# A change to a kernel

A Trainium2 kernel in raw Bass. Each change is traced through the code before it is run; then its result is given, and at the end why.

## The inputs

From the reference program:

~~~python
D_MODEL = 1024
BATCH = 1
SEQ = 256
DEPTH = 1
D_MIX = D_MODEL
D_POOL = D_MIX // 2
D_ATTN = D_MIX - D_POOL
POOL_WINDOWS = (2, 4, 8, 16)
N_POOL_GROUPS = len(POOL_WINDOWS)
POOL_GROUP_DIM = D_POOL // N_POOL_GROUPS
HEAD_DIM = 64
N_HEADS = D_ATTN // HEAD_DIM
DILATION_PAIRS = ((128, 1), (512, 4), (2048, 16))
Q_BLOCK = 128
D_PROJ_IN = D_POOL + 3 * D_ATTN
D_FF = 2816
N_MOD = 9
EPS = 1e-6
DEPTH_2 = 2
N_MIXERS = 2
N_HEADS_2 = D_MODEL // HEAD_DIM
MIX_WIDTH = N_HEADS_2 * HEAD_DIM
N_KV_A = max(1, N_HEADS_2 // 8)
N_KV_B = max(1, N_HEADS_2 // 4)
WINDOW = 128
MOBA_BLOCK = 256
MOBA_TOPK = 3
MOBA_Q_CHUNK = 16
ROPE_THETA = 10000.0
NORM_EPS = 1e-5
NEG = -1e30
N_LAYERS_A = (DEPTH_2 + 1) // 2
N_LAYERS_B = DEPTH_2 // 2
IN_A = 2 * MIX_WIDTH + 2 * N_KV_A * HEAD_DIM
IN_B = 2 * MIX_WIDTH + 2 * N_KV_B * HEAD_DIM
_drawn_inputs = setup_inputs
def setup_inputs(seed=0):
    out = dict(first_inputs(seed))
    for name, value in second_inputs(seed + 1).items():
        if name != "x":
            out[name + "_2"] = value
    return out
def setup_inputs(seed=0):
    import zlib
    import numpy as np
    out = dict(_drawn_inputs(seed))
    spreads = {}
    factors = {'b_ada': 2.69,
     'g_ffn1': 7.367,
     'g_mix': 4.872,
     'pool_scale': 5.284,
     'g_ffn2': 7.279,
     'norm_g_2': 8.0,
     'sinks_a_2': 5.317,
     'final_g_2': 2.943}
    for name, (base, spread) in spreads.items():
        noise = np.random.default_rng([zlib.crc32(name.encode()), seed]).standard_normal(out[name].shape)
        drawn = base * np.exp(spread * noise) if base else spread * noise
        out[name] = jnp.asarray(drawn.astype(out[name].dtype))
    for name, factor in factors.items():
        out[name] = (out[name] * factor).astype(out[name].dtype)
    return out
~~~

## The kernel

This version passes the check below. Parts that the changes do not touch are left out, as marked.

~~~python
from contextlib import ExitStack
import numpy as np
import concourse.bass as bass
from concourse import mybir
F32 = mybir.dt.float32
F32R = mybir.dt.float32r
ALU = mybir.AluOpType
ACT = mybir.ActivationFunctionType
AX_X = mybir.AxisListType.X
P = 128
S = 256
D = 1024
DC = D // P
F = 2816
UC = 256
UNIT = DC * UC
FB = F // UC
# ... lines 18 to 22 left out
MOD_UNITS = 9 * D // UC
MOD_START = 2 * D // UC
# ... lines 25 to 51 left out
MIX_NORM = {"pool": 1, "window": 4, "causal": 5}
def mixer_plan():
    u, p, r, h, g, y, z = 3 * FB, 0, 0, 0, 0, 0, 0
    mods = MOD_START
    plans = {}
    for name in ("pool", "window", "causal"):
# ... lines 58 to 66 stand in the diff
            for i in range(1, 4):
                order += [f"Q{i}", f"TPV{i - 1}", "ROTQ", f"Z{i}", f"SC{i}"]
            order += ["OUTA", "TPV3", "OUTB", "OUT1", "OUT2", "OUT3"]
        for what in order:
# ... lines 71 to 73 left out
            if kind in ("U", "K", "V", "KV", "Q", "Z", "W"):
                st.update(job=True, p=p, first=p == first_job)
# ... lines 76 to 86 left out
            elif kind in ("ROTK", "ROTQ"):
# ... lines 88 to 92 left out
            elif kind == "MOD":
                st["h"] = h
                mods = i + 2
            elif kind == "TPV":
# ... lines 97 to 99 left out
            elif kind in ("OUTA", "OUTB", "OUT"):
                st["u"] = u
                st["first_y"] = first_y
                if kind != "OUTA":
# ... lines 104 to 107 left out
        for st, after in zip(steps, steps[1:]):
            st["next"] = after
        if name == "pool":
            u += 3 * FB
        plans[name] = steps
# ... lines 113 to 127 stand in the diff
def build(nc, x, c, w_ada, b_ada, g_ffn1, w1_gate, w1_up, w1_down, g_mix, w_in, w_pool, pool_scale, w_out,
          g_ffn2, w2_gate, w2_up, w2_down, g_final, norm_g_2, w_in_a_2, sinks_a_2, w_in_b_2, w_out_2,
          final_g_2, shape_consts, out):
    with ExitStack() as ctx:
        def sb(name, shape, dt=F32):
            return ctx.enter_context(nc.sbuf_tensor(name, shape, dt))
        def sem(name):
            return ctx.enter_context(nc.semaphore(name))
        raw = sb("raw", [P, NS, UNIT])
# ... lines 137 to 143 stand in the diff
        sq = sb("sq", [P, 4, S])
        tn = sb("tn", [P, 4, S])
        std = sb("std", [P, S])
        rstd = sb("rstd", [P, S])
        xo = sb("xo", [P, 2, D])
# ... lines 149 to 169 left out
        gainT = sb("gainT", [P, 60])
        cT = sb("cT", [P, DC])
        mod = sb("mod", [P, 72])
# ... lines 173 to 179 stand in the diff
        nm = sb("nm", [P, 4, 2])
        den = sb("den", [P, 4, 2])
        esink = sb("esink", [P, 4, 2])
# ... lines 183 to 185 left out
        acc = [ctx.enter_context(nc.psum_tensor(f"acc{i}", [P, 512], F32)) for i in range(4)]
        sc = [ctx.enter_context(nc.psum_tensor(f"sc{i}", [P, 512], F32)) for i in range(2)]
        tp0 = ctx.enter_context(nc.psum_tensor("tp0", [P, 512], F32))
        stat = ctx.enter_context(nc.psum_tensor("stat", [P, 512], F32))
        tp = [tp0, acc[2]]
        rot_ps = acc[2]
# ... lines 192 to 197 stand in the diff
        ident = consts[:, C_IDENT:C_IDENT + P]
        rotation = consts[:, C_ROT:C_ROT + P]
        cos2 = consts[:, C_COS:C_COS + S].unsqueeze(1).to_broadcast([P, 2, S])
        sin2 = consts[:, C_SIN:C_SIN + S].unsqueeze(1).to_broadcast([P, 2, S])
# ... lines 202 to 204 left out
        start_slots = [ada[:, 0], ada[:, 1]] + [raw[:, n, :].rearrange("p (c n) -> p c n", c=DC) for n in (2, 0, 1)]
        c_mul = cT[:, :].unsqueeze(2).to_broadcast([P, DC, UC])
# ... lines 207 to 209 left out
        ffn_used = sem("ffn_used")
        consts_in = sem("consts_in")
# ... lines 212 to 217 stand in the diff
        ada_in = [sem(f"ada_in{s}") for s in range(2)]
        set_done = sem("set_done")
        rows_t = sem("rows_t")
        gains_done = sem("gains_done")
        c_done = sem("c_done")
        x_t = sem("x_t")
# ... lines 224 to 229 stand in the diff
        sq_done = sem("sq_done")
        sqs_done = sem("sqs_done")
# ... lines 232 to 279 left out
        in_w = {"pool": by_chunk(w_in[0]), "window": by_chunk(w_in_a_2[0]), "causal": by_chunk(w_in_b_2[0])}
        out_w = {"pool": by_chunk(w_out[0]), "window": by_chunk(w_out_2[0]), "causal": by_chunk(w_out_2[1])}
        first_col = {"pool": dict(U=0, Q=512, K=1024, V=1536), "window": dict(Q=0, KV=1024, Z=1280),
                     "causal": dict(Q=0, K=1024, V=1280, Z=1536)}
# ... lines 284 to 288 left out
        def head_place(mixer, local):
            kv = {"pool": local // 2, "window": local // 8, "causal": local // 4}[mixer]
            v = {"pool": local, "window": local // 8, "causal": local // 4}[mixer]
            return local % 2, kv, HD * v
        @block.sync
        def _(sp):
            def load_unit(u, view, add=0, reps=None):
                if u >= NS or reps is not None:
                    sp.wait_ge(lo_done, u - NS + 1 + (3 * reps if reps is not None else 0))
                sp.dma_start(raw[:, u % NS, :].rearrange("p (c n) -> p c n", c=view.shape[1]),
# ... lines 299 to 306 stand in the diff
            sp.dma_start(consts[:, 0:P], shape_consts[:, 0:P]).then_inc(consts_in, 16)
            sp.dma_start(rowsA, b_ada.rearrange("a (k p) -> (a k) p", p=P)).then_inc(rows_in, 16)
            sp.dma_start(xo[:, :, :], x[0].rearrange("(b p) n -> p b n", p=P)).then_inc(x_in, 16)
            for a in range(MOD_START):
                if a >= 5:
                    sp.wait_ge(macc_done, a - 4)
                sp.dma_start(start_slots[a % 5], w_ada_v[:, :, a * UC:(a + 1) * UC]).then_inc(ada0_in[a % 5], 16)
            sp.wait_ge(macc_done, 4)
            load_unit(0, ffn_w[0][0][:, :, 0:UC])
            sp.wait_ge(macc_done, 5)
            load_unit(1, ffn_w[0][1][:, :, 0:UC])
            sp.wait_ge(macc_done, 6)
            load_ada(8)
            sp.wait_ge(macc_done, MOD_START)
            for f in range(2):
                base = FFN_UNIT[f]
                gate, up, down = ffn_w[f]
                if f == 1:
                    load_unit(base, gate[:, :, 0:UC])
                    load_unit(base + 1, up[:, :, 0:UC])
                    load_ada(32)
                    load_ada(33)
                first = f == 0
                if first:
                    sp.dma_start(rows8(raw, 2), gate[:, :, UC:2 * UC]).then_inc(landed[2], 16)
# ... lines 332 to 339 stand in the diff
                        load_unit(u + 1, up[:, :, bass.ds(j * UC + UC, UC)], reps=j)
# ... lines 341 to 355 stand in the diff
                        n = st["i"] if st["kind"] != "OUTB" else 0
                        if st["kind"] in ("OUTB", "OUT"):
                            load_unit(st["u"], out_w[name][:, :, n * UC:(n + 1) * UC])
                        else:
                            at = first_col[name][st["kind"]] + n * UC
                            load_unit(st["u"], in_w[name][:, :, at:at + UC])
# ... lines 362 to 369 stand in the diff
                sp.dma_start(out[0].rearrange("(b p) n -> p b n", p=P)[:, :, j * UC:(j + 1) * UC],
                             xo[:, :, j * UC:(j + 1) * UC]).then_inc(out_sent, 16)
            sp.wait_ge(out_sent, 64)
        @block.gpsimd
        def _(pool):
            steps = [0]
            def link(ins):
# ... lines 377 to 386 stand in the diff
                    if m > 1:
                        pool.wait_ge(sqs_done, 3 * (k - 1) + m - 1)
                    first = sq[:, 0] if m == 1 else std[:, :]
                    nc.gpsimd.tensor_tensor(std[:, :], first, sq[:, m], ALU.add).then_inc(sqs_done, 1)
# ... lines 391 to 394 left out
            for a in range(MOD_START):
                if not by_act(a):
                    pool.wait_ge(ada0_in[a % 5], 16 * (a // 5 + 1))
                    nc.gpsimd.tensor_tensor(start_slots[a % 5], start_slots[a % 5], c_mul,
# ... lines 399 to 408 stand in the diff
                slope = 2.0 ** (-8.0 * (h + 1) / 8)
                link(nc.gpsimd.tensor_scalar(alibi[:, h % 2], consts[:, C_DIST:C_DIST + SW], -slope, None, ALU.mult))
                nc.gpsimd.tensor_tensor(alibi[:, h % 2], alibi[:, h % 2], consts[:, C_MULT:C_MULT + SW],
                                        ALU.add).then_inc(alibi_done, 1)
            def pooling(g):
                src = tmp[:, g]
                own = tmp[:, g, 8:8 + S]
                for i in range(g + 1):
                    to = pw[:, i % 2]
                    link(nc.gpsimd.tensor_tensor(to[:, 8:8 + S], src[:, 8:8 + S], src[:, 8 - 2 ** i:8 - 2 ** i + S],
                                                 ALU.add))
                    src = to
                win = src[:, 8:8 + S]
                link(nc.gpsimd.tensor_scalar(win, win, 1.0 / 2 ** (g + 1), None, ALU.mult))
                link(nc.gpsimd.tensor_tensor(win[:, 0:16], win[:, 0:16],
                                             consts[:, C_COUNT + 16 * g:C_COUNT + 16 * (g + 1)], ALU.mult))
# ... lines 425 to 431 stand in the diff
            bias(1)
            pool.wait_ge(hlo_done, FB)
            link(nc.gpsimd.memset(tmp[:, :, 0:8], 0.0))
            for st in PLANS["pool"]:
                if st["kind"] == "U":
                    pool.wait_ge(job_out, st["p"] + 1)
                    pooling(2 * st["i"])
                    pooling(2 * st["i"] + 1)
# ... lines 440 to 450 stand in the diff
        def _(act):
            def high(u, reps=None, by=None):
                if u >= UNITS:
                    return
                n = 16 * (u // NS + 1)
                act.wait_ge(landed[u % NS], n + 16 * reps if reps is not None else n)
                nc.scalar.activation(whi[:, u % NS], raw[:, u % NS], ACT.Copy).then_inc(hi_done, 1)
# ... lines 458 to 468 left out
            def deviation(k):
                act.wait_ge(ss_done, DC + 5 * k)
                eps = tiny[:, 0:1] if k <= 3 else tiny[:, 1:2]
                nc.scalar.activation(std[:, :], ss_ps, ACT.Sqrt, bias=eps, scale=1.0 / D).then_inc(std_done, 1)
# ... lines 473 to 477 left out
            def product(a):
                if a < MOD_START:
                    to = start_slots[a % 5]
                    act.wait_ge(ada0_in[a % 5], 16 * (a // 5 + 1))
                else:
                    to = ada[:, ADA_SLOT[a]]
                    act.wait_ge(ada_in[ADA_SLOT[a]], ada_landings(a))
                for ch in range(DC):
                    ins = nc.scalar.activation(to[:, ch], to[:, ch], ACT.Copy, scale=cT[:, ch:ch + 1])
                ins.then_inc(aprod_done, 1)
            def job(st):
# ... lines 489 to 494 left out
                elif kind == "K":
                    to = kd[:, 2 * i:2 * i + 2] if mixer == "pool" else kraw[:, :, :]
# ... lines 497 to 510 left out
                else:
                    if i:
                        act.wait_ge(ylo_done, st["y"])
                    for n in range(2):
                        ch = 48 + 2 * i + n
# ... lines 516 to 524 left out
            def duplicate(st):
                act.wait_ge(rope_done, st["r"] + 1)
                for half in range(2):
                    for src in range(2):
                        if st["mixer"] == "window":
                            to, of = kd[64 * half:64 * half + 64, src], kraw[64 * src:64 * src + 64, 0]
                        else:
                            to, of = kd[64 * half:64 * half + 64, src::2], kraw[64 * src:64 * src + 64, :]
# ... lines 533 to 559 left out
            def mixer(name):
                before = None
                for st in PLANS[name]:
# ... lines 563 to 567 left out
                    elif st["kind"] == "ROTK":
                        duplicate(st)
                    elif st["kind"] == "SC":
                        softmax(st)
                        if before["kind"] == "Z":
                            high(before["u"] + NS)
                    elif st["kind"] == "TPV":
                        early = before["kind"] == "Q"
                        outputs(st, early)
                        if early:
                            high(before["u"] + NS)
                    elif st["kind"] in ("OUTB", "OUT"):
                        j = st["i"]
                        if name == "causal":
# ... lines 582 to 585 left out
                            if j == 0:
                                load_sqrt(k)
                            squares(k, range(2 * j, 2 * j + 2))
# ... lines 589 to 596 stand in the diff
                base, n0 = FFN_UNIT[f], FB * f
                done = (FB * 3 - 1) * f
                def silu(i, reps=None):
                    add = reps if reps is not None else 0
                    if n0 + i > 0:
                        act.wait_ge(hid_done, n0 + i + add)
                    nc.scalar.activation(silu_g, sc[0][:, :].rearrange("p (b n) -> p b n", b=2),
                                         ACT.Silu).then_inc(silu_done, 1)
                def hidden_high(i, reps=None):
                    act.wait_ge(hid_done, n0 + i + 1 + (reps if reps is not None else 0))
                    nc.scalar.activation(hhi[:, :, :], hidden, ACT.Copy).then_inc(hhi_done, 1)
                act.wait_ge(ffn_used, done + 1)
                silu(0)
                high(base + 3)
# ... lines 611 to 626 stand in the diff
                rows = g.rearrange("a (k p) -> (a k) p", p=P)
                act.dma_start(rowsB[at:at + rows.shape[0], :], rows).then_inc(rows_in, 16)
            act.dma_start(rowsB[24:32, :], g_final.rearrange("(k p) -> k p", p=P)).then_inc(rows_in, 16)
            act.wait_ge(gains_done, 2)
            nc.scalar.activation(cT[:, :], gainT[:, 52:60], ACT.Silu).then_inc(c_done, 1)
# ... lines 632 to 635 left out
            product(1)
            deviation(0)
            product(3)
            product(5)
            product(7)
            high(0)
            norm_high(0)
            high(1)
            high(2)
# ... lines 645 to 647 left out
            high(FFN_UNIT[0] + 3 * FB + 2)
# ... lines 649 to 651 left out
            high(FFN_UNIT[1] + 2)
            ffn(1)
            deviation(3)
            high(FFN_UNIT[1] + 3 * FB + 2)
# ... lines 656 to 662 stand in the diff
            high(PLANS["causal"][0]["u"] + 2)
            mixer("causal")
            load_sqrt(7)
# ... lines 666 to 672 left out
            nc.scalar.activation(fst[:, 1], fst[:, 0], ACT.Sqrt, bias=tiny[:, 1:2], scale=1.0 / D).then_inc(fstd_done, 1)
        @block.vector
        def _(dve):
            steps = [0]
            def link(ins):
                steps[0] += 1
                ins.then_inc(dve_step, 1)
                dve.wait_ge(dve_step, steps[0])
            def low(u, reps=None):
                if u >= UNITS:
                    return
                dve.wait_ge(hi_done, u + 1 + (3 * reps if reps is not None else 0))
                nc.vector.tensor_tensor(wlo[:, u % NS], raw[:, u % NS], whi[:, u % NS].bitcast(F32),
                                        ALU.subtract).then_inc(lo_done, 1)
            def residual(k, chunks=range(DC)):
                for m in chunks:
# ... lines 689 to 693 left out
                    else:
                        gate = mod[:, 40 + m:41 + m] if k == 2 else gate_h[:, k // 2, m:m + 1]
                        ins = nc.vector.scalar_tensor_tensor(out=hT[:, m], in0=upd, scalar=gate, in1=hT[:, m],
                                                             op0=ALU.mult, op1=ALU.add)
                    ins.then_inc(res_done, 1)
            def inverse_deviation(k):
                dve.wait_ge(std_done, k + 1)
                link(nc.vector.reciprocal(rstd[:, :], std[:, :]))
            def normalise(k):
                if k > 0:
                    inverse_deviation(k)
                for m in range(DC + 1):
                    if m < DC:
                        if k == 3:
                            nc.vector.scalar_tensor_tensor(out=hT[:, m], in0=hT[:, m], scalar=norm_gain(k, m),
                                                           in1=rstd[:, :], op0=ALU.mult,
                                                           op1=ALU.mult).then_inc(res_done, 1)
# ... lines 711 to 713 left out
                        nc.vector.scalar_tensor_tensor(out=tn[:, m % 4], in0=hT[:, m], scalar=norm_gain(k, m),
                                                       in1=rstd[:, :], op0=ALU.mult, op1=ALU.mult).then_inc(t_done, 1)
                    if m > 0 and k != 3:
                        n = m - 1
                        dve.wait_ge(nhi_done, DC * tnum[k] + n + 1)
# ... lines 719 to 738 stand in the diff
            def coefficient(k):
                return nc.vector.scalar_tensor_tensor(
                    out=coefA[:, k], in0=mod[:, 24 * k + 8:24 * k + 16], scalar=1.0,
                    in1=gainT[:, gain_col[k]:gain_col[k] + 8], op0=ALU.add, op1=ALU.mult)
            def job(st):
# ... lines 744 to 748 left out
                elif st["kind"] == "Q" and st["next"]["kind"] in ("TPV", "ROTK") or st["next"]["kind"] == "SC":
# ... lines 750 to 752 left out
            def rope(st):
# ... lines 754 to 757 left out
                if one:
                    src, ps = kraw[:, 0], rot_ps[:, 0:S]
                    a, b, to, co, si = rope_c[:, 0], rope_s[:, 0], kraw[:, 0], cos1, sin1
                else:
                    src = kraw[:, :, :] if st["kind"] == "ROTK" else qraw[:, :, :]
                    ps = rot_ps[:, :].rearrange("p (b n) -> p b n", b=2)
                    a, b, co, si = rope_c, rope_s, cos2, sin2
                    to = kraw[:, :, :] if st["kind"] == "ROTK" else qT[:, :, :]
                nc.vector.tensor_tensor(a, src, co, ALU.mult).then_inc(dve_step, 1)
# ... lines 767 to 769 left out
                nc.vector.tensor_tensor(to, a, b, ALU.add).then_inc(rope_done, 1)
            def masked_max(st, n):
# ... lines 772 to 786 left out
                if st["mixer"] == "window":
                    head = st["local"] + n
                    nc.vector.tensor_scalar(nm[:, s], mx[:, s], sinks[:, head:head + 1], -1.0, ALU.max,
                                            ALU.mult).then_inc(nm_done, 1)
                else:
                    nc.vector.tensor_scalar(nm[:, s], mx[:, s], -1.0, None, ALU.mult).then_inc(nm_done, 1)
# ... lines 793 to 803 left out
            def outputs(st):
                for n in range(2):
# ... lines 806 to 815 left out
                    ch = y_chunk(st, n)
# ... lines 817 to 819 left out
            def mixer(name):
                before, query = None, None
                for st in PLANS[name]:
# ... lines 823 to 831 left out
                    elif kind == "SC":
# ... lines 833 to 843 left out
                    elif kind == "TPV":
# ... lines 845 to 847 left out
                    elif kind in ("OUTB", "OUT"):
                        if name != "causal":
                            residual(MIX_NORM[name] + 1, range(2 * st["i"], 2 * st["i"] + 2))
# ... lines 851 to 858 stand in the diff
            def gate(st):
                dve.wait_ge(job_out, st["p"] + 1)
                pair = acc[st["p"] % 2][:, :].rearrange("p (b n) -> p b n", b=2)
                nc.vector.scalar_tensor_tensor(out=sz[:, :, :], in0=sz[:, :, :], scalar=1.0, in1=pair, op0=ALU.add,
                                               op1=ALU.mult).then_inc(z_done, 1)
            def ffn(f):
                base, n0 = FFN_UNIT[f], FB * f
                done = (FB * 3 - 1) * f
                up_ps = sc[1][:, :].rearrange("p (b n) -> p b n", b=2)
                def hidden_product(i, reps=None):
                    add = reps if reps is not None else 0
                    dve.wait_ge(silu_done, n0 + i + 1 + add)
                    if n0 + i > 0:
                        dve.wait_ge(hlo_done, n0 + i + add)
                    nc.vector.tensor_tensor(hidden, silu_g, up_ps, ALU.mult).then_inc(hid_done, 1)
                def hidden_low(i, reps=None):
                    dve.wait_ge(hhi_done, n0 + i + 1 + (reps if reps is not None else 0))
                    nc.vector.tensor_tensor(hlo[:, :, :], hidden, hhi[:, :, :].bitcast(F32),
                                            ALU.subtract).then_inc(hlo_done, 1)
                low(base + 3)
                dve.wait_ge(ffn_used, done + 2)
                hidden_product(0)
# ... lines 881 to 887 stand in the diff
                        u = base + 2
                        low(u + 3, reps=j)
                        dve.wait_ge(ffn_used, 3 * j + (done + 4))
                        hidden_product(1, reps=j)
                        low(u + 4, reps=j)
                        hidden_low(1, reps=j)
# ... lines 894 to 907 stand in the diff
                    link(nc.vector.tensor_scalar(gate_h[:, 1], mod[:, 64:72], 0.5, None, ALU.mult))
                else:
                    dve.wait_ge(mod_done, 19)
                    link(nc.vector.tensor_scalar(gate_h[:, 0], mod[:, 16:24], 0.5, None, ALU.mult))
# ... lines 912 to 918 stand in the diff
            nc.vector.memset(tiny[:, 2:3], 0.0).then_inc(set_done, 1)
            dve.wait_ge(rows_t, 2)
# ... lines 921 to 926 left out
            for a in range(MOD_START):
                reduce_products(a)
                if a == 1:
                    inverse_deviation(0)
            mod_out(0, MOD_START)
            dve.wait_ge(mod_done, MOD_START)
            link(coefficient(0))
            normalise(0)
# ... lines 935 to 941 stand in the diff
            dve.wait_ge(tables_in, 16)
            mixer("pool")
            dve.wait_ge(mod_done, 32)
            link(coefficient(2))
            normalise(2)
            low(FFN_UNIT[1] + 2)
            ffn(1)
# ... lines 949 to 955 stand in the diff
            mixer("causal")
# ... lines 957 to 962 stand in the diff
                    ins = nc.vector.scalar_tensor_tensor(
                        out=xo[:, b, j * UC:(j + 1) * UC], in0=acc[j][:, b * S:(b + 1) * S],
                        scalar=fst[:, 2, b:b + 1], in1=fgain[:, j * UC:(j + 1) * UC], op0=ALU.mult, op1=ALU.mult)
                ins.then_inc(res_out, 1)
        @block.tensor
        def _(pe):
            mm = nc.tensor.matmul
            def split_product(to, stat_hi, stat_lo, mov_hi, mov_lo, first, last):
                mm(to, stat_hi, mov_hi, start=first, stop=False, skip_group_check=True)
                mm(to, stat_hi, mov_lo, start=False, stop=False, skip_group_check=True)
                return mm(to, stat_lo, mov_hi, start=False, stop=last, skip_group_check=True)
            def sum_squares(k, m, first, last=False):
                if m is None:
# ... lines 976 to 978 left out
                src = std[:, :] if m is None else sq[:, m % 4]
                mm(ss_ps, ones[:, :], src, start=first, stop=last).then_inc(ss_done, 1)
            def sums_within(k, n):
                if n == 6:
                    sum_squares(k, None, True)
                elif n == 7:
                    sum_squares(k, 4, False)
                    sum_squares(k, 5, False)
            def sums_after(k):
# ... lines 988 to 999 stand in the diff
                if k is not None:
                    order = [(m, ch) for ch in range(DC) for m in chunks]
                for m, ch in order:
                    if k is not None and m == 0:
                        pe.wait_ge(nlo_done, DC * tnum[k] + ch + 1)
                    at = slice(m * P, (m + 1) * P)
                    ins = split_product(bank[:, m * S:(m + 1) * S], hi[:, ch, at], lo[:, ch, at],
                                        nhi[:, ch], nlo[:, ch], ch == 0 and (k is None or m == 0), ch == DC - 1)
                return ins
            def project_rows(bank, slot, col, width, at0):
                hi, lo = rows8(whi, slot), rows8(wlo, slot)
                for b in range(2):
                    for ch in range(DC):
                        tok = slice(b * P, (b + 1) * P)
                        to = bank[:, at0 + b * width:at0 + (b + 1) * width]
                        w = slice(col, col + width)
                        mm(to, nhi[:, ch, tok], hi[:, ch, w], start=(ch == 0), stop=False, skip_group_check=True)
                        mm(to, nhi[:, ch, tok], lo[:, ch, w], start=False, stop=False, skip_group_check=True)
                        ins = mm(to, nlo[:, ch, tok], hi[:, ch, w], start=False, stop=(ch == DC - 1),
# ... lines 1019 to 1057 left out
            def rotate(st):
# ... lines 1059 to 1065 left out
                else:
                    src = kraw if st["kind"] == "ROTK" else qraw
                    mm(rot_ps[:, :], rotation, src[:, :, :].rearrange("p b n -> p (b n)"), start=True,
                       stop=True).then_inc(rot_done, 1)
            def scores(st, heads):
                if st["mixer"] == "pool":
                    pe.wait_ge(job_out, st["q"] + 1)
                    pe.wait_ge(mod_done, st["mods"])
# ... lines 1074 to 1076 left out
                for n in heads:
# ... lines 1078 to 1081 left out
                    part = slice(64 * half, 64 * half + 64)
# ... lines 1083 to 1093 left out
            def values(st, n):
# ... lines 1095 to 1099 left out
                part = slice(64 * half, 64 * half + 64)
                to = o_ps[n // 2]
# ... lines 1102 to 1117 left out
            def y_ready(st, ch):
                pe.wait_ge(ylo_done, st["first_y"] + (ch // 2 + 1 if ch < 4 else ch - 1)
# ... lines 1120 to 1129 left out
            def out_rows(st, j, b, chunks, last):
                hi, lo = rows8(whi, st["u"] % NS), rows8(wlo, st["u"] % NS)
                tok = slice(b * P, (b + 1) * P)
                to = acc[j][:, b * S:(b + 1) * S]
# ... lines 1134 to 1212 left out
            def ffn(f):
                base, n0, k = FFN_UNIT[f], FB * f, FFN_NORM[f]
                def gate(u, i, reps=None, norm=None):
                    add = reps if reps is not None else 0
                    pe.wait_ge(lo_done, u + 1 + 3 * add)
                    if n0 + i > 0:
                        pe.wait_ge(silu_done, n0 + i + add)
                    project(sc[0], u % NS, norm).then_inc(ffn_used, 1)
                def up(u, i, reps=None):
                    add = reps if reps is not None else 0
                    pe.wait_ge(lo_done, u + 1 + 3 * add)
                    if n0 + i > 0:
                        pe.wait_ge(hid_done, n0 + i + add)
                    project(sc[1], u % NS).then_inc(ffn_used, 1)
                def down(u, i, reps=None):
                    add = reps if reps is not None else 0
                    hi, lo = rows2(whi, u % NS), rows2(wlo, u % NS)
                    pe.wait_ge(lo_done, u + 1 + 3 * add)
                    pe.wait_ge(hlo_done, n0 + i + 1 + add)
# ... lines 1232 to 1237 left out
                gate(base, 0, norm=k)
                up(base + 1, 0)
                for bank in acc:
# ... lines 1241 to 1247 stand in the diff
                        for m, ins in down(base + 4, 0, reps=j):
                            if m == DC - 1:
                                ins.then_inc(ffn_used, 1)
# ... lines 1251 to 1257 stand in the diff
                    ins.then_inc(delta, 1)
                    if f == 0 and m == 5:
                        mod_sum(19, mod2_ps[:, 0:2])
                    if f == 1 and m == 1:
                        mod_sum(34, mod2_ps[:, 0:2])
                        mod_sum(35, mod2_ps[:, 2:4])
# ... lines 1264 to 1294 left out
def heads_before_rotations():
    done = 0
    for name in ("pool", "window", "causal"):
        for st in PLANS[name]:
            if st["kind"] == "TPV":
                done = st["h"] + 4
# ... lines 1301 to 1321 left out
~~~

## The check

Each version is built for the chip and then run in the instruction-level simulator with its race detector on. The run must end, and the outputs must be finite and agree with the reference within bounds. A version can fail by a data race, a semaphore race, a deadlock, NaN or inf, wrong values, a read of memory that it has not written, or a refusal by the build. The simulator fills memory that was never written with NaN and refuses most reads of bytes that still belong to an earlier tile. The race detector takes semaphore waits and drains, with what follows from them, as order. Queue order serves between TensorE's matmuls and transposes, except in the row-tile case below; on another engine it does not order a compute instruction's write after an earlier compute instruction's read, whatever the distance. It also counts as data races, when nothing orders them, two engines on one PSUM bank and 32-partition quadrant, reads included; two matmuls from different row tiles of one tiling mode into one bank and quadrant; and two Pool instructions in which different Q7 cores both read or both write the same 16 partitions, the cores being counted from each operand's start partition. A wait on an engine's compute instruction covers its earlier compute instructions. Most reads of SBUF or PSUM bytes last written under another tensor's name are refused, padding included.

## Change 1, to the kernel above

~~~diff
--- before.py
+++ after.py
@@ -58,9 +58,9 @@
         steps = []
         first_job, first_head, first_pair, first_y, first_rot = p, h, g, y, r
         if name == "pool":
-            order = ["U0", "MAC20", "U1", "K0", "MOD20", "MAC22", "K1", "V0", "MOD22", "MAC24", "Q0", "V1",
-                     "SC0", "W0", "W1", "MOD24", "MAC26", "Q1", "TPV0", "SC1", "OUTA", "MOD26", "TPV1", "MAC28",
-                     "OUTB", "OUT1", "MOD28", "MAC30", "OUT2", "MOD30", "OUT3"]
+            order = ["U0", "MAC24", "U1", "K0", "MOD24", "K1", "MAC26", "V0", "Q0", "MOD26", "V1", "SC0", "W0", "W1",
+                     "MAC28", "Q1", "TPV0", "SC1", "OUTA", "MOD28", "TPV1", "MAC30", "OUTB", "OUT1", "MOD30", "OUT2",
+                     "OUT3"]
         else:
             order = ["KV0", "Q0"] if name == "window" else ["K0", "V0", "Q0"]
             order += ["ROTK", "ROTQ", "Z0", "SC0"]
@@ -113,15 +113,23 @@
     assert u == 3 * FB + 12 + 3 * FB + 13 + 14
     return plans, u
 PLANS, UNITS = mixer_plan()
-ADA_SLOT = {a: 1 if 9 <= a < 20 else a % 2 for a in range(MOD_START, MOD_UNITS)}
+BY_POOL = (20, 21, 22, 23, 25, 27, 29, 31)
+BY_DVE = tuple(a for a in range(MOD_START, MOD_UNITS) if a not in BY_POOL)
+ADA_SLOT = {a: 0 if a in BY_POOL or a in (8, 32, 34) else 1 for a in range(MOD_START, MOD_UNITS)}
 def ada_landings(a):
     return 16 * sum(ADA_SLOT[n] == ADA_SLOT[a] for n in range(MOD_START, a + 1))
 def by_act(a):
-    return (a < MOD_START or 20 <= a < 32) and a % 2 == 1 or a == 22
+    return a % 2 == 1
 def products(a, act):
     return sum(by_act(n) == act for n in range(a + 1))
+def macc_slot(a):
+    if a < MOD_START:
+        return a % 2
+    if a in BY_POOL:
+        return 2 + BY_POOL.index(a) % 2
+    return 1 if 9 <= a < 20 else BY_DVE.index(a) % 2
 def slot_before(a):
-    return max([n for n in range(MOD_START, a) if ADA_SLOT[n] == ADA_SLOT[a]], default=-1) + 1
+    return max([n for n in range(MOD_START, a) if ADA_SLOT[n] == ADA_SLOT[a]], default=None)
 FFN_UNIT = (0, 3 * FB + 12)
 FFN_NORM = (0, 2)
 RESIDUAL = {1: 0, 2: 1, 3: 2, 5: 3}
@@ -137,7 +145,7 @@
         whi = sb("whi", [P, NS, UNIT], F32R)
         wlo = sb("wlo", [P, NS, UNIT], F32R)
         ada = sb("ada", [P, 2, DC, UC])
-        macc = sb("macc", [P, 2, UC])
+        macc = sb("macc", [P, 4, UC])
         hT = sb("hT", [P, DC, S])
         nhi = sb("nhi", [P, DC, S], F32R)
         nlo = sb("nlo", [P, DC, S], F32R)
@@ -173,7 +181,6 @@
         coefA = sb("coefA", [P, 3, DC])
         gate_h = sb("gate_h", [P, 2, DC])
         sinks = sb("sinks", [P, 16])
-        fgain = sb("fgain", [P, D])
         tiny = sb("tiny", [P, 4])
         junk = sb("junk", [P, 8])
         mx = sb("mx", [P, 4, 2])
@@ -192,6 +199,8 @@
         o_ps = [acc[3], stat]
         ss_ps = stat[:, 0:S]
         mod0_ps, mod1_ps, mod2_ps = sc[1][:, 0:16], stat[:, S:S + 4], sc[0][:, 0:4]
+        mod3_ps = tp0[:, 0:8]
+        fgain = ada[:, 0, 0:4, :].rearrange("p c n -> p (c n)")
         rope_c, rope_s = tn[:, 0:2], tn[:, 2:4]
         rowsA = kd[0:72, 0, 0:P]
         rowsB = kd[0:60, 1, 0:P]
@@ -212,6 +221,7 @@
         wpool_in = sem("wpool_in")
         tables_in = sem("tables_in")
         late_in = sem("late_in")
+        gain_in = sem("gain_in")
         rows_in = sem("rows_in")
         x_in = sem("x_in")
         ada0_in = [sem(f"ada0_in{s}") for s in range(5)]
@@ -224,6 +234,9 @@
         prod_done = sem("prod_done")
         aprod_done = sem("aprod_done")
         macc_done = sem("macc_done")
+        part_done = sem("part_done")
+        pmacc_done = sem("pmacc_done")
+        pmod_cols = sem("pmod_cols")
         mod_cols = sem("mod_cols")
         mod_done = sem("mod_done")
         res_done = sem("res_done")
@@ -299,8 +312,11 @@
                              view).then_inc(landed[u % NS], 16)
             def load_ada(a, reps=None):
                 col = a * UC if reps is None else reps * UC + a * UC
-                if slot_before(a):
-                    sp.wait_ge(macc_done, slot_before(a) + (reps if reps is not None else 0))
+                n = slot_before(a)
+                if n in BY_POOL:
+                    sp.wait_ge(pmacc_done, BY_POOL.index(n) + 1)
+                elif n is not None:
+                    sp.wait_ge(macc_done, MOD_START + BY_DVE.index(n) + 1 + (reps if reps is not None else 0))
                 sp.dma_start(ada[:, ADA_SLOT[a]], w_ada_v[:, :, bass.ds(col, UC)]).then_inc(ada_in[ADA_SLOT[a]], 16)
             sp.dma_start(rowsB[52:60, :], c.rearrange("a (k p) -> (a k) p", p=P)).then_inc(rows_in, 16)
             sp.dma_start(rowsB[0:8, :], g_ffn1.rearrange("a (k p) -> (a k) p", p=P)).then_inc(rows_in, 16)
@@ -332,8 +348,9 @@
                     load_ada(9)
                     load_unit(3, up[:, :, UC:2 * UC])
                     load_unit(4, down[:, 0:2, :])
+                    load_ada(20)
                     sp.dma_start(consts[:, P:C_END], shape_consts[:, P:C_END]).then_inc(tables_in, 16)
-                for start, end in ((1, FB - 1),) if first else ((0, 4), (4, FB - 1)):
+                for start, end in ((1, 3), (3, 5), (5, 7), (7, FB - 1)) if first else ((0, 4), (4, FB - 1)):
                     with sp.Fori(start, end) as j:
                         u = base + 2
                         load_unit(u, gate[:, :, bass.ds(j * UC + UC, UC)], reps=j)
@@ -341,15 +358,21 @@
                         load_unit(u + 2, down[:, bass.ds(j * 2, 2), :], reps=j)
                         if first:
                             load_ada(10, reps=j - 1)
+                    if first and end < FB - 1:
+                        load_ada(21 + (end - 3) // 2)
                     if end == 4:
                         load_ada(34)
                         load_ada(35)
                 load_unit(base + 32, down[:, 2 * (FB - 1):2 * FB, :])
                 if first:
                     sp.dma_start(wpool[:, :, :], w_pool[0].rearrange("g c d -> c g d")).then_inc(wpool_in, 16)
-                    ada_after = {3 * FB: (19,), 3 * FB + 1: (20,), 3 * FB + 2: (21,), 3 * FB + 5: (22, 23), 3 * FB + 7: (24, 25),
-                                 3 * FB + 9: (26, 27), 3 * FB + 10: (28, 29), 3 * FB + 11: (30, 31)}
+                    ada_after = {3 * FB: (19,), 3 * FB + 1: (24,), 3 * FB + 2: (25,), 3 * FB + 4: (26, 27),
+                                 3 * FB + 6: (28, 29), 3 * FB + 9: (30, 31)}
                 for name in ("pool",) if first else ("window", "causal"):
+                    if name == "causal":
+                        sp.wait_ge(macc_done, MOD_START + len(BY_DVE))
+                        sp.dma_start(fgain, final_g_2.rearrange("(a n) -> a n", a=1).to_broadcast([P, D])
+                                     ).then_inc(gain_in, 16)
                     for st in PLANS[name]:
                         if "u" not in st or st["kind"] == "OUTA":
                             continue
@@ -362,8 +385,6 @@
                         for a in ada_after.get(st["u"], ()):
                             load_ada(a)
                 if first:
-                    sp.dma_start(fgain[:, :], final_g_2.rearrange("(a n) -> a n", a=1).to_broadcast([P, D])
-                                 ).then_inc(late_in, 16)
                     sp.dma_start(sinks[:, :], sinks_a_2.to_broadcast([P, 16])).then_inc(late_in, 16)
             for j in range(4):
                 sp.wait_ge(res_out, j + 1)
@@ -377,10 +398,14 @@
                 steps[0] += 1
                 ins.then_inc(pool_step, 1)
                 pool.wait_ge(pool_step, steps[0])
-            def product(a, reps=None):
-                to = ada[:, ADA_SLOT[a]]
-                pool.wait_ge(ada_in[ADA_SLOT[a]], ada_landings(a) + (16 * reps if reps is not None else 0))
-                nc.gpsimd.tensor_tensor(to, to, c_mul, ALU.mult).then_inc(prod_done, 1)
+            def add_parts(a):
+                part, n = ada[:, ADA_SLOT[a]], BY_POOL.index(a)
+                pool.wait_ge(aprod_done, MOD_START // 2 + n + 1)
+                link(nc.gpsimd.tensor_tensor(part[:, 0:4], part[:, 0:4], part[:, 4:8], ALU.add))
+                link(nc.gpsimd.tensor_tensor(part[:, 0:2], part[:, 0:2], part[:, 2:4], ALU.add))
+                if n >= 2:
+                    pool.wait_ge(pmod_cols, n - 1)
+                nc.gpsimd.tensor_tensor(macc[:, 2 + n % 2], part[:, 0], part[:, 1], ALU.add).then_inc(pmacc_done, 1)
             def add_squares(k):
                 for m in range(1, 4):
                     pool.wait_ge(sq_done, DC * k + m + 1)
@@ -399,10 +424,8 @@
                                             ALU.mult).then_inc(prod_done, 1)
             pool.wait_ge(hi_done, 1)
             nc.gpsimd.tensor_tensor(wlo[:, 0], raw[:, 0], whi[:, 0].bitcast(F32), ALU.subtract).then_inc(lo_done, 1)
-            product(8)
-            product(9)
-            with pool.Fori(0, FB - 1) as j:
-                product(10, reps=j)
+            for a in (20, 21, 22, 23):
+                add_parts(a)
             def bias(h):
                 if h >= 2:
                     pool.wait_ge(sm_read, h - 1)
@@ -425,7 +448,6 @@
                 ins = nc.gpsimd.tensor_tensor(own, win, own, ALU.subtract)
                 ins.then_inc(pooled, 1)
                 pool.wait_ge(pooled, g + 1)
-            product(20)
             add_squares(1)
             pool.wait_ge(tables_in, 16)
             bias(0)
@@ -440,11 +462,9 @@
                 elif st["kind"] == "SC":
                     for h in range(max(2, 4 * st["i"]), 4 * st["i"] + 4):
                         bias(h)
-                elif st["kind"] == "MAC" and st["i"] > 20 and not by_act(st["i"]):
-                    product(st["i"])
+                elif st["kind"] == "MAC":
+                    add_parts(st["i"] + 1)
             add_squares(2)
-            for a in range(32, MOD_UNITS):
-                product(a)
             for k in range(3, 6):
                 add_squares(k)
         @block.scalar
@@ -589,8 +609,6 @@
                         if j < 3 or name == "causal":
                             high(st["u"] + NS)
                     elif st["kind"] == "MAC":
-                        if by_act(st["i"]):
-                            product(st["i"])
                         product(st["i"] + 1)
                     before = st
             def ffn(f):
@@ -611,16 +629,19 @@
                 act.wait_ge(ffn_used, done + 2)
                 high(base + 4)
                 hidden_high(0)
-                with act.Fori(0, FB - 1) as j:
-                    u = base + 2
-                    act.wait_ge(ffn_used, 3 * j + (done + 3))
-                    silu(1, reps=j)
-                    high(u + 3, reps=j)
-                    act.wait_ge(ffn_used, 3 * j + (done + 4))
-                    high(u + 4, reps=j)
-                    act.wait_ge(ffn_used, 3 * j + (done + 5))
-                    hidden_high(1, reps=j)
-                    high(u + 5, reps=j)
+                for start, end in ((0, 1), (1, 4), (4, 6), (6, 8), (8, FB - 1)) if f == 0 else ((0, FB - 1),):
+                    with act.Fori(start, end) as j:
+                        u = base + 2
+                        act.wait_ge(ffn_used, 3 * j + (done + 3))
+                        silu(1, reps=j)
+                        high(u + 3, reps=j)
+                        act.wait_ge(ffn_used, 3 * j + (done + 4))
+                        high(u + 4, reps=j)
+                        act.wait_ge(ffn_used, 3 * j + (done + 5))
+                        hidden_high(1, reps=j)
+                        high(u + 5, reps=j)
+                    if end < FB - 1:
+                        product({1: 20, 4: 21, 6: 22, 8: 23}[end])
                 load_sqrt(FFN_NORM[f] + 1)
                 squares(FFN_NORM[f] + 1)
             for at, g in ((8, g_mix), (16, g_ffn2), (32, norm_g_2), (48, pool_scale)):
@@ -656,7 +677,7 @@
             squares(4)
             deviation(4)
             norm_high(4)
-            act.wait_ge(late_in, 32)
+            act.wait_ge(late_in, 16)
             mixer("window")
             deviation(5)
             norm_high(5)
@@ -719,20 +740,42 @@
                         nc.vector.scalar_tensor_tensor(out=nlo[:, n], in0=tn[:, n % 4], scalar=norm_shift(k, n),
                                                        in1=nhi[:, n].bitcast(F32), op0=ALU.add,
                                                        op1=ALU.subtract).then_inc(nlo_done, 1)
-            def reduce_products(a, reps=None):
-                add = reps if reps is not None else 0
-                dve.wait_ge(aprod_done if by_act(a) else prod_done, products(a, by_act(a)) + add)
-                slot = a % 2 if a < MOD_START else ADA_SLOT[a]
-                last = max([n for n in range(a) if (n % 2 if n < MOD_START else ADA_SLOT[n]) == slot], default=-1)
-                if last >= 0:
-                    dve.wait_ge(mod_cols, last + 1 + add)
-                src = start_slots[a % 5] if a < MOD_START else ada[:, slot]
-                nc.vector.tensor_reduce(macc[:, slot], src.rearrange("p c n -> p n c"), AX_X,
+            def reduce_products(a):
+                dve.wait_ge(aprod_done if by_act(a) else prod_done, products(a, by_act(a)))
+                if a >= 2:
+                    dve.wait_ge(mod_cols, a - 1)
+                nc.vector.tensor_reduce(macc[:, a % 2], start_slots[a % 5].rearrange("p c n -> p n c"), AX_X,
                                         ALU.add).then_inc(macc_done, 1)
+            def multiply_add(a, reps=None):
+                n, add = BY_DVE.index(a), reps if reps is not None else 0
+                part, to = ada[:, ADA_SLOT[a]], macc[:, macc_slot(a)]
+                dve.wait_ge(ada_in[ADA_SLOT[a]], ada_landings(a) + 16 * add)
+                dve.wait_ge(mod_cols, MOD_START + n - 1 + (1 if reps is not None else 0) + add)
+                for ch in range(DC):
+                    if ch == 0:
+                        ins = nc.vector.tensor_scalar(to, part[:, ch], cT[:, ch:ch + 1], None, ALU.mult)
+                    else:
+                        dve.wait_ge(part_done, 7 * n + ch + 7 * add)
+                        ins = nc.vector.scalar_tensor_tensor(out=to, in0=part[:, ch], scalar=cT[:, ch:ch + 1], in1=to,
+                                                             op0=ALU.mult, op1=ALU.add)
+                    if ch < DC - 1:
+                        ins.then_inc(part_done, 1)
+                ins.then_inc(macc_done, 1)
             def mod_out(a, count=2, reps=None):
                 n = 2 * count
-                dve.wait_ge(mod_cols, a + count + (reps if reps is not None else 0))
-                ps = mod0_ps if a == 0 else (mod2_ps if 19 <= a < 32 and reps is None or a == 34 else mod1_ps)[:, 0:n]
+                if a == 20 or a in (24, 26, 28, 30):
+                    dve.wait_ge(pmod_cols, BY_POOL.index(a + count - 1) + 1)
+                if a >= MOD_START and a != 20:
+                    dve.wait_ge(mod_cols, MOD_START + BY_DVE.index(a if a < 32 else a + 1) + 1 +
+                                (reps if reps is not None else 0))
+                elif a == 0:
+                    dve.wait_ge(mod_cols, MOD_START)
+                if a == 0:
+                    ps = mod0_ps
+                elif a == 20:
+                    ps = mod3_ps
+                else:
+                    ps = (mod2_ps if 19 <= a < 32 and reps is None or a == 34 else mod1_ps)[:, 0:n]
                 at = 2 * a if reps is None else reps * 2 + 2 * a
                 nc.vector.tensor_tensor(mod[:, bass.ds(at, n)], ps, biasT[:, bass.ds(at, n)],
                                         ALU.add).then_inc(mod_done, count)
@@ -851,8 +894,7 @@
                         if st["i"] < 3 or name == "causal":
                             low(st["u"] + NS)
                     elif kind == "MAC":
-                        reduce_products(st["i"])
-                        reduce_products(st["i"] + 1)
+                        multiply_add(st["i"])
                     elif kind == "MOD":
                         mod_out(st["i"])
                     before = st
@@ -881,7 +923,7 @@
                 low(base + 4)
                 hidden_low(0)
                 if f == 0:
-                    reduce_products(9)
+                    multiply_add(9)
                     mod_out(8, 1)
                 for start, end in ((0, FB - 1),) if f == 0 else ((0, 2), (2, 6), (6, FB - 1)):
                     with dve.Fori(start, end) as j:
@@ -894,14 +936,14 @@
                         low(u + 5, reps=j)
                         if f == 0:
                             mod_out(9, 1, reps=j)
-                            reduce_products(10, reps=j)
+                            multiply_add(10, reps=j)
                     if end == 2:
-                        reduce_products(32)
-                        reduce_products(33)
+                        multiply_add(32)
+                        multiply_add(33)
                     elif end == 6:
                         mod_out(32)
-                        reduce_products(34)
-                        reduce_products(35)
+                        multiply_add(34)
+                        multiply_add(35)
                 if f == 1:
                     mod_out(34)
                     dve.wait_ge(mod_done, MOD_UNITS)
@@ -912,7 +954,8 @@
                 residual(FFN_NORM[f] + 1)
                 if f == 0:
                     mod_out(19, 1)
-                    dve.wait_ge(mod_done, 20)
+                    mod_out(20, 4)
+                    dve.wait_ge(mod_done, 24)
                     link(coefficient(1))
             nc.vector.memset(tiny[:, 0:1], EPS1)
             nc.vector.memset(tiny[:, 1:2], EPS2)
@@ -935,7 +978,7 @@
             dve.wait_ge(lo_done, 1)
             low(1)
             low(2)
-            reduce_products(8)
+            multiply_add(8)
             ffn(0)
             normalise(1)
             low(FFN_UNIT[0] + 3 * FB + 2)
@@ -949,7 +992,7 @@
             normalise(3)
             low(FFN_UNIT[1] + 3 * FB + 2)
             normalise(4)
-            dve.wait_ge(late_in, 32)
+            dve.wait_ge(late_in, 16)
             mixer("window")
             normalise(5)
             low(PLANS["causal"][0]["u"] + 2)
@@ -957,6 +1000,7 @@
             dve.wait_ge(fss_done, 4)
             nc.vector.tensor_reduce(fst[:, 0], fss[:, :, :], AX_X, ALU.add).then_inc(fsum_done, 1)
             dve.wait_ge(fstd_done, 1)
+            dve.wait_ge(gain_in, 16)
             link(nc.vector.reciprocal(fst[:, 2], fst[:, 1]))
             for j in range(4):
                 for b in range(2):
@@ -988,12 +1032,16 @@
                 sum_squares(k, 6, False)
                 sum_squares(k, 7, False, True)
             def mod_sum(a, to, reps=None):
-                pe.wait_ge(macc_done, a + 1 + (reps if reps is not None else 0))
-                slot = a % 2 if a < MOD_START else ADA_SLOT[a]
+                if a in BY_POOL:
+                    pe.wait_ge(pmacc_done, BY_POOL.index(a) + 1)
+                else:
+                    n = a if a < MOD_START else MOD_START + BY_DVE.index(a)
+                    pe.wait_ge(macc_done, n + 1 + (reps if reps is not None else 0))
+                slot = macc_slot(a)
                 for n in range(2):
                     ins = mm(to[:, n:n + 1], macc[:, slot, n * P:(n + 1) * P], ones[:, 0:1],
                              start=True, stop=True)
-                ins.then_inc(mod_cols, 1)
+                ins.then_inc(pmod_cols if a in BY_POOL else mod_cols, 1)
             def project(bank, slot, k=None, chunks=(0, 1)):
                 hi, lo = rows8(whi, slot), rows8(wlo, slot)
                 order = [(m, ch) for m in chunks for ch in range(DC)]
@@ -1241,7 +1289,7 @@
                     mm(bank[:, :], zero_r[:, 0:P], zero_r[:, :], start=True, stop=False, skip_group_check=True)
                 if f == 0:
                     mod_sum(8, mod1_ps[:, 0:2])
-                for start, end in ((0, FB - 1),) if f == 0 else ((0, 3), (3, FB - 1)):
+                for start, end in ((0, 3), (3, 6), (6, 8), (8, FB - 1)) if f == 0 else ((0, 3), (3, FB - 1)):
                     with pe.Fori(start, end) as j:
                         gate(base + 2, 1, reps=j)
                         up(base + 3, 1, reps=j)
@@ -1251,7 +1299,10 @@
                         if f == 0:
                             pe.wait_ge(mod_done, 9 + j)
                             mod_sum(9, mod1_ps[:, 0:2], reps=j)
-                    if end == 3:
+                    if f == 0:
+                        n = {3: 0, 6: 1, 8: 2, FB - 1: 3}[end]
+                        mod_sum(20 + n, mod3_ps[:, 2 * n:2 * n + 2])
+                    elif end == 3:
                         mod_sum(32, mod1_ps[:, 0:2])
                         mod_sum(33, mod1_ps[:, 2:4])
                 for m, ins in down(base + 32, FB - 1):
~~~

### Trace

**1. Hunks in order.**
- Pool plan: MAC20/22 and MOD20/22 are removed and the others move earlier.
- Tables: `BY_POOL`, `BY_DVE`, `ADA_SLOT`, `macc_slot`, `by_act`, `slot_before`.
- Memory: `macc` has 4 slots, `fgain` becomes a view of `ada[:, 0]`, and `mod3_ps` is `tp0[:, 0:8]`.
- Semaphores: `gain_in`, `part_done`, `pmacc_done`, `pmod_cols` are added.
- SP: `load_ada` has new waits, the first FFN loop is split, `ada_after` is remapped, and the `fgain` DMA moves before causal; `late_in` reaches 16.
- Pool: `product` becomes `add_parts`.
- ACT: the loop is split, with products 20 to 23 between the parts.
- - DVE: `multiply_add` replaces reduction for the units 8 and up that are in `BY_DVE`, `mod_out(20, 4)` is added, and a `gain_in` wait is added.
- PE: `mod_sum` uses two counters, and the loop is split for units 20 to 23.

**2. Tables.** `BY_DVE` is 8..19 at indices 0..11, then 24, 26, 28, 30, 32, 33, 34, 35 at 12..19. Slot 0 of `ada` takes 8, 20, 21, 22, 23, 25, 27, 29, 31, 32, 34, with landings 16, 32, ..., 176. Slot 1 takes 9..19 (16..176), 24 (192), 26, 28, 30, 33, 35. SP issues both sequences in exactly that order.

**3. Is `macc` overwritten before PE reads it?** The DVE wait is `MOD_START + n - 1`, plus 1 + j in the loop.
- Unit 8: 7, and slot 0's last user was unit 6.
- Unit 9: 8, after unit 7.
- Unit 10+j: 10+j, which is reached by the sum of 9+j. That holds for j=0 (10), j=5 (15) and j=9 (19).
- Unit 24: 19, where slot 0's last user is unit 8.
- Unit 26: 20, the sum of 19.
- Units 28, 30, 32, 33, 34, 35: 21 to 26; index n-2 or earlier is the last user in each case.

Slots 2 and 3 use `pool.wait_ge(pmod_cols, n - 1)`. Unit 22 waits for 1 (the sum of 20), and 25 waits for 3 (the sum of 22). Each wait names the right reader.

**4. The in-place chain on DVE.** Each job increments `part_done` seven times, and channel ch waits for `7 * n + ch`. For unit 10+j the value is 14 + ch + 7j; at j=9, ch=7 it is 84, and 11 earlier jobs give 77 plus 7. The eighth instruction increments `macc_done`. Every accumulate therefore waits for the previous write.

**5. Who orders DVE's new read of `cT`?** ACT writes it with `c_done`. DVE has already waited for `aprod_done` of product(7), a later ACT compute instruction than the `cT` write, and a wait on a compute instruction covers an engine's earlier compute instructions. The scalar is a `[P, 1]` operand, legal on the Vector engine.

**6. Pool chain.** `add_parts(20)` waits for `aprod_done` >= 5. Products 1, 3, 5, 7 give 4 and product(20) gives 5; unit 25 waits for 9. The first two adds are under `link`, and the third increments `pmacc_done`. All operands are SBUF and start at partition 0, so each core stays on its own partitions. The Trainium skill's GPSIMD page warns that Pool order alone is no barrier between cores; here the waits exist as well.

**7. Does SP hang in the first FFN?** `load_ada(20)` waits for `macc_done` >= 9, which is unit 8's job after `low(2)`; units 0, 1 and 2 are already requested.
- Load 21 follows SP j=2 and waits for `pmacc_done` 1. ACT product(20) follows ACT j=0, which needs units 5, 6, 7 from SP j=1.
- Load 22 follows SP j=4 and waits for 2. product(21) follows ACT j=3, which needs units 14 to 16, loaded at SP j=4.
- Load 23 follows SP j=6 and waits for 3. product(22) follows ACT j=5, needing units 20 to 22 from SP j=6. `add_parts(22)` also needs `pmod_cols` 1, after PE j=2.
- product(23) follows ACT j=7; its load came earlier.

PE sums 20, 21, 22, 23 after j=2, 5, 7, 9, each later than its product's loop trip. `add_parts(23)` needs the sum of 21, after j=5. There is no cycle.

**8. The tail and the pool mixer.** Units are U0 33, U1 34, K0 35, K1 36, V0 37, Q0 38, V1 39, Q1 40, OUTB 41, OUT1 42, OUT2 43, OUT3 44.
- Load 24 after unit 34 waits for `macc_done` 20. Unit 19's job follows `low` of unit 34, already loaded.
- Load 25 after unit 35 waits for `pmacc_done` 4.
- Loads 26 and 27 after unit 37 wait for 21 and 5. MAC24 follows U0, which reaches only unit 36.
- Loads 28 and 29 after unit 39 wait for 22 and 6. MAC26 follows K1, whose lookahead is 39. This is tight, yet unit 39 is requested first.
- Loads 30 and 31 after unit 42 wait for 23 and 7. MAC28 follows V1, whose lookahead is 42, also requested first.

Load 32 waits for `pmacc_done` 8 and load 33 for `macc_done` 24, both from MAC30. Loads 34 and 35 wait for 25 and 26. The lookahead sites for plain jobs are partly left out, so the distance NS=3 is taken from the printed `high(before["u"] + NS)`.

**9. `mod_done` totals.** 8, then 9, then ten in the loop to 19, unit 19 to 20, `mod_out(20, 4)` to 24, matching `dve.wait_ge(mod_done, 24)`. MOD24 to MOD30 give 26 to 32, as `coefficient(2)` needs, and 32/34 give 36. `mod_out(24)` waits for `mod_cols` 21 and `pmod_cols` 5, both sums of its pair. SC0 now has `mods` 28, and MOD26 precedes it on DVE, so the score write into `sc[0]` is held and can proceed.

**10. Does `tp0` collide?** PE writes columns 0 to 7 in four sums; each matmul has `start=True` and nothing accumulates there. The start flag clears bits only, as the Trainium skill's PSUM page states, so earlier columns survive. DVE reads after `pmod_cols` 4, when every column is written. PE's next `tp0` use lies in the mixer, after `nlo_done` of `normalise(1)`, which DVE issues after this read. The startup transposes that feed `hT` and the gains before the first projections use `acc` and `sc[0]`, not `tp0`; their lines are left out.

**11. Is `fgain` overwritten or read early?** SP waits for `macc_done` >= 28, all 20 DVE jobs, so unit 34's reads of `ada[:, 0]` are over, and Pool's unit 31 ended before load 32. No printed later line writes slot 0. The view is 4 × 256 contiguous elements of the same tensor. DVE waits for `gain_in` 16 before the output products. With one DMA left on `late_in`, both printed waits become 16. Space falls by 4 KiB and grows by 2 KiB.

**12. Plan neighbours.** Code keyed on `before` or `next` sees Q0 followed by MOD26, not V1; neither is TPV, ROTK or SC. V1→SC0, Q1→TPV0 and MOD→TPV1 keep their kinds. PE's MOD branch is left out; its place after SC1 and OUTA is kept, now for MOD28.

**13. Weighing.** No printed line gives a fault. The riskiest new access is Pool's in-place sum and the next DMA into `ada[:, 0]`, closed by `sp.wait_ge(pmacc_done, BY_POOL.index(n) + 1)`. The remaining risk is in the omitted PE MOD branch and in the tight SP order. The forecast is a pass.

Verdict before the run: it passes the check (chance of passing: 84 in 100).

### Result

The version passed the check. It also gave the right result on a Trainium2 chip.

## Why change 1 passed

A near version failed with a data race:

~~~text
PsumBankConflict: PSUM bank conflict (core 0): DVE READ(stat) and the earlier PE WRITE(stat) both use PSUM bank 7, partitions 0-31, and nothing orders them: the earlier instruction is PE instruction #584 and engine DVE is only synchronized with PE instructions through #582.
Prior Instruction I-3424 :  PE Matmult out=[dt.float32@stat_set+265:[[512, 128], [1, 1]]] in=[dt.float32@ones_set:[[128, 128], [1, 1]], dt.float32@macc_set+640:[[1024, 128], [1, 128]]] start_tensor_calc=True stop_tensor_calc=True tile_size=(128, 128) tile_position=(0, 0)  update:S[pmod_cols]++1
[cut]
~~~

From that version to this one:

~~~diff
--- before.py
+++ after.py
@@ -200,5 +200,5 @@
         ss_ps = stat[:, 0:S]
         mod0_ps, mod1_ps, mod2_ps = sc[1][:, 0:16], stat[:, S:S + 4], sc[0][:, 0:4]
-        mod3_ps = stat[:, S + 8:S + 16]
+        mod3_ps = tp0[:, 0:8]
         fgain = ada[:, 0, 0:4, :].rearrange("p c n -> p (c n)")
         rope_c, rope_s = tn[:, 0:2], tn[:, 2:4]
@@ -368,5 +368,5 @@
                     sp.dma_start(wpool[:, :, :], w_pool[0].rearrange("g c d -> c g d")).then_inc(wpool_in, 16)
                     ada_after = {3 * FB: (19,), 3 * FB + 1: (24,), 3 * FB + 2: (25,), 3 * FB + 4: (26, 27),
-                                 3 * FB + 6: (28, 29), 3 * FB + 8: (30, 31)}
+                                 3 * FB + 6: (28, 29), 3 * FB + 9: (30, 31)}
                 for name in ("pool",) if first else ("window", "causal"):
                     if name == "causal":
~~~

The weakest place is the PSUM home of the sums of units 20 to 23. PE makes them between loop parts, while DVE still reads `mod1_ps`, which lies in `stat`. The line that keeps it right is `mod3_ps = tp0[:, 0:8]`.

In the near version `mod3_ps` was `stat[:, S + 8:S + 16]`. The message's `stat+265` is column S + 9, `macc_set+640` is the second half of slot 2, and `pmod_cols` is incremented. That is the last matmul of `mod_sum(20, ...)`, after PE trip j=2. The DVE read is likely `mod_out(9, 1, reps=j)` at j=2. It waits only for `mod_cols` 12, from the sum of unit 11, which fits "through #582", two matmuls before #584. Disjoint columns do not help: the check's stated rule and the PSUM page forbid two engines on one bank and quadrant at once.

In `tp0`, the printed DVE read of these sums, `mod_out(20, 4)`, waits for `pmod_cols` 4, so all four are complete.

The other differing line is a separate matter. With loads 30 and 31 placed after unit 41, SP would wait for `macc_done` 23 (MAC28) before requesting unit 42, which V1's lookahead needs ahead of MAC28. That would likely be a deadlock. The near version's run does not show it, since the message reports only the race, in the first FFN.

The trace in hindsight. Step 10 decided it: four sums in `tp0`, read after `pmod_cols` 4. It did not say why `stat` would fail. Step 8 closed the second differing line by "also requested first": unit 42 precedes loads 30 and 31.

The recount agrees: units 0 to 7 bring `mod_cols` to 8 and units 8 to 10 bring it to 11, so unit 11's sum makes it 12; j=2 of `mod_out(9, ...)` waits for 8 + 1 + 1 + 2 = 12.

Steps 8, 10 and 12 leaned on left-out lookahead, `tp0` users and PE's MOD branch; the pass settles these for the simulator, and the chip run gave the right result.

To carry over. When a change adds matmul sums under a new semaphore, list every other engine's reads of the chosen PSUM bank, not only of its columns, and check that each is ordered against the new writes.
